# A change to a kernel

A Trainium2 kernel in Tile for eight cores. Each change is traced through the code before it is run; then its result is given, and at the end why.

## The reference

~~~python
import jax, jax.numpy as jnp
from jax import lax
import numpy as np
D_MODEL = 1024
BATCH = 1
SEQ = 512
DEPTH = 2
N_MIXERS = 2
CHUNK = 64
RMS_EPS = 1e-6
RWKV_HEAD = 64
RWKV_HEADS = D_MODEL // RWKV_HEAD
DECAY_LORA = max(32, int(round(1.8 * D_MODEL ** 0.5 / 32)) * 32)
A_LORA = max(32, int(round(1.8 * D_MODEL ** 0.5 / 32)) * 32)
GATE_LORA = max(32, int(round(0.6 * D_MODEL ** 0.8 / 32)) * 32)
GN_EPS = 64e-5
N_SHIFT_MIX = 6
SGU_BLOCK = 128
D_SGU = D_MODEL
SGU_GROUPS = 8
SGU_GROUP_DIM = D_SGU // SGU_GROUPS
LN_EPS = 1e-5
D_FF = -(-8 * D_MODEL // (3 * 256)) * 256
N_A = (DEPTH + 1) // N_MIXERS + (0 if N_MIXERS == 2 else 0)
N_B = DEPTH // N_MIXERS
kernel_name = "rwkv7_sgu_interleaved_sandwich_trunk"
def _rmsnorm(x, g):
    x32 = x.astype(jnp.float32)
    y = x32 * lax.rsqrt(jnp.mean(x32 * x32, axis=-1, keepdims=True) + RMS_EPS)
    return (y * g.astype(jnp.float32)).astype(x.dtype)
def _token_shift(x):
    return jnp.pad(x[:, :-1], ((0, 0), (1, 0), (0, 0)))
def _rwkv7_scan(r, w, k, v, a, b):
    B, T, H, N = r.shape
    def step(S, inp):
        r_t, w_t, k_t, v_t, a_t, b_t = inp
        sa = jnp.einsum('bhij,bhj->bhi', S, a_t)
        S = (S * w_t[:, :, None, :]
             + sa[..., None] * b_t[:, :, None, :]
             + v_t[..., None] * k_t[:, :, None, :])
        y = jnp.einsum('bhij,bhj->bhi', S, r_t)
        return S, y
    xs = tuple(jnp.moveaxis(t, 1, 0) for t in (r, w, k, v, a, b))
    S0 = jnp.zeros((B, H, N, N), jnp.float32)
    _, y = lax.scan(step, S0, xs)
    return jnp.moveaxis(y, 0, 1)
def _rwkv7_time_mix(x, mix, w_rkv, w0, w1, w2, a0, a1, a2, g1, g2,
                    k_k, k_a, r_k, gn_w, gn_b, w_o):
    B, T, D = x.shape
    H, N = RWKV_HEADS, RWKV_HEAD
    f32 = jnp.float32
    xx = _token_shift(x) - x
    xs = x[None] + xx[None] * mix[:, None, None, :]
    r, k, v = jnp.einsum('cbtd,cde->cbte', xs[:3], w_rkv)
    xw, xa, xg = xs[3], xs[4], xs[5]
    w_raw = (w0 + jnp.tanh(xw @ w1) @ w2).astype(f32)
    w_log = -jax.nn.softplus(-w_raw) - 0.5
    decay = jnp.exp(-jnp.exp(w_log))
    a = jax.nn.sigmoid(a0 + (xa @ a1) @ a2)
    g = jax.nn.sigmoid(xg @ g1) @ g2
    heads = lambda t: t.reshape(B, T, H, N).astype(f32)
    kk = heads(k * k_k)
    kk = kk / jnp.maximum(jnp.sqrt(jnp.sum(kk * kk, axis=-1, keepdims=True)), 1e-12)
    k = k * (1.0 + (a - 1.0) * k_a)
    r_h, k_h, v_h, a_h = heads(r), heads(k), heads(v), heads(a)
    y = _rwkv7_scan(r_h, decay.reshape(B, T, H, N), k_h, v_h, -kk, kk * a_h)
    mu = jnp.mean(y, axis=-1, keepdims=True)
    var = jnp.mean(jnp.square(y - mu), axis=-1, keepdims=True)
    y = (y - mu) * lax.rsqrt(var + GN_EPS)
    y = y * gn_w.reshape(H, N).astype(f32) + gn_b.reshape(H, N).astype(f32)
    y = y + jnp.sum(r_h * k_h * r_k.astype(f32), axis=-1, keepdims=True) * v_h
    y = y.reshape(B, T, D).astype(x.dtype)
    return (y * g) @ w_o
def _sgu_mixer(x, w_in, b_in, ln_w, ln_b, ws, bs, w_out):
    B, T, D = x.shape
    h = jax.nn.gelu(x @ w_in + b_in, approximate=False)
    u, v = jnp.split(h, 2, axis=-1)
    v32 = v.astype(jnp.float32)
    mu = jnp.mean(v32, axis=-1, keepdims=True)
    var = jnp.mean(jnp.square(v32 - mu), axis=-1, keepdims=True)
    v = ((v32 - mu) * lax.rsqrt(var + LN_EPS) * ln_w.astype(jnp.float32)
         + ln_b.astype(jnp.float32)).astype(x.dtype)
    n_blk = T // SGU_BLOCK
    vb = v.reshape(B, n_blk, SGU_BLOCK, SGU_GROUPS, SGU_GROUP_DIM)
    chunk_id = jnp.arange(SGU_BLOCK) // CHUNK
    mask = chunk_id[None, :] <= chunk_id[:, None]
    ws_m = jnp.where(mask[None], ws, jnp.zeros((), ws.dtype))
    s = jnp.einsum('gij,bnjgc->bnigc', ws_m, vb) + bs.T[None, None, :, :, None]
    s = s.reshape(B, T, D_SGU)
    return (u * s) @ w_out
def _swiglu(x, w_gate, w_up, w_down):
    return (jax.nn.silu(x @ w_gate) * (x @ w_up)) @ w_down
def setup_float32(seed: int = 0) -> dict:
    key = jax.random.key(0)
    ks = jax.random.split(key, 32)
    D = D_MODEL
    nrm = lambda k, shape, scale: jax.random.normal(k, shape, jnp.float32) * scale
    return {
        "x": nrm(ks[0], (BATCH, SEQ, D), 1.0),
        "norm_gains": 1.0 + nrm(ks[1], (DEPTH, 4, D), 0.1),
        "rwkv_mix": jax.random.uniform(ks[2], (N_A, N_SHIFT_MIX, D), jnp.float32),
        "rwkv_w_rkv": nrm(ks[3], (N_A, 3, D, D), D ** -0.5),
        "rwkv_w0": jax.random.uniform(ks[4], (N_A, D), jnp.float32, -6.5, -1.5),
        "rwkv_w1": nrm(ks[5], (N_A, D, DECAY_LORA), D ** -0.5),
        "rwkv_w2": nrm(ks[6], (N_A, DECAY_LORA, D), 0.5 * DECAY_LORA ** -0.5),
        "rwkv_a0": nrm(ks[7], (N_A, D), 0.1),
        "rwkv_a1": nrm(ks[8], (N_A, D, A_LORA), D ** -0.5),
        "rwkv_a2": nrm(ks[9], (N_A, A_LORA, D), 0.5 * A_LORA ** -0.5),
        "rwkv_g1": nrm(ks[10], (N_A, D, GATE_LORA), D ** -0.5),
        "rwkv_g2": nrm(ks[11], (N_A, GATE_LORA, D), GATE_LORA ** -0.5),
        "rwkv_k_k": 0.85 + nrm(ks[12], (N_A, D), 0.05),
        "rwkv_k_a": 1.0 + nrm(ks[13], (N_A, D), 0.05),
        "rwkv_r_k": -0.04 + nrm(ks[14], (N_A, RWKV_HEADS, RWKV_HEAD), 0.02),
        "rwkv_gn_w": 1.0 + nrm(ks[15], (N_A, D), 0.1),
        "rwkv_gn_b": nrm(ks[16], (N_A, D), 0.02),
        "rwkv_w_o": nrm(ks[17], (N_A, D, D), D ** -0.5),
        "sgu_w_in": nrm(ks[18], (N_B, D, 2 * D_SGU), D ** -0.5),
        "sgu_b_in": nrm(ks[19], (N_B, 2 * D_SGU), 0.02),
        "sgu_ln_w": 1.0 + nrm(ks[20], (N_B, D_SGU), 0.1),
        "sgu_ln_b": nrm(ks[21], (N_B, D_SGU), 0.02),
        "sgu_ws": nrm(ks[22], (N_B, SGU_GROUPS, SGU_BLOCK, SGU_BLOCK), SGU_BLOCK ** -0.5),
        "sgu_bs": 1.0 + nrm(ks[23], (N_B, SGU_GROUPS, SGU_BLOCK), 0.1),
        "sgu_w_out": nrm(ks[24], (N_B, D_SGU, D), D_SGU ** -0.5),
        "ffn_w_gate": nrm(ks[25], (DEPTH, D, D_FF), D ** -0.5),
        "ffn_w_up": nrm(ks[26], (DEPTH, D, D_FF), D ** -0.5),
        "ffn_w_down": nrm(ks[27], (DEPTH, D_FF, D), D_FF ** -0.5),
    }
def reference_float32(x, norm_gains,
              rwkv_mix, rwkv_w_rkv, rwkv_w0, rwkv_w1, rwkv_w2, rwkv_a0, rwkv_a1, rwkv_a2,
              rwkv_g1, rwkv_g2, rwkv_k_k, rwkv_k_a, rwkv_r_k, rwkv_gn_w, rwkv_gn_b, rwkv_w_o,
              sgu_w_in, sgu_b_in, sgu_ln_w, sgu_ln_b, sgu_ws, sgu_bs, sgu_w_out,
              ffn_w_gate, ffn_w_up, ffn_w_down):
    for i in range(DEPTH):
        j = i // N_MIXERS
        h = _rmsnorm(x, norm_gains[i, 0])
        if i % N_MIXERS == 0:
            h = _rwkv7_time_mix(h, rwkv_mix[j], rwkv_w_rkv[j], rwkv_w0[j], rwkv_w1[j],
                                rwkv_w2[j], rwkv_a0[j], rwkv_a1[j], rwkv_a2[j], rwkv_g1[j],
                                rwkv_g2[j], rwkv_k_k[j], rwkv_k_a[j], rwkv_r_k[j],
                                rwkv_gn_w[j], rwkv_gn_b[j], rwkv_w_o[j])
        else:
            h = _sgu_mixer(h, sgu_w_in[j], sgu_b_in[j], sgu_ln_w[j], sgu_ln_b[j],
                           sgu_ws[j], sgu_bs[j], sgu_w_out[j])
        x = x + _rmsnorm(h, norm_gains[i, 1])
        h = _rmsnorm(x, norm_gains[i, 2])
        h = _swiglu(h, ffn_w_gate[i], ffn_w_up[i], ffn_w_down[i])
        x = x + _rmsnorm(h, norm_gains[i, 3])
    return x
_drawn_inputs = setup_float32
def setup_float32(seed=0):
    import zlib
    import numpy as np
    out = dict(_drawn_inputs(seed))
    spreads = {}
    factors = {'rwkv_w1': 3.001,
     'rwkv_w2': 2.974,
     'rwkv_gn_b': 2.967,
     'sgu_b_in': 4.129,
     'sgu_ln_b': 7.808}
    for name, (base, spread) in spreads.items():
        noise = np.random.default_rng([zlib.crc32(name.encode()), seed]).standard_normal(out[name].shape)
        drawn = base * np.exp(spread * noise) if base else spread * noise
        out[name] = __import__('jax').numpy.asarray(drawn.astype(out[name].dtype))
    for name, factor in factors.items():
        out[name] = (out[name] * factor).astype(out[name].dtype)
    return out
def setup_inputs():
    return {k: jnp.asarray(v).astype(jnp.bfloat16) for k, v in setup_float32(0).items()}
def reference(**inputs):
    out = reference_float32(**{k: v.astype(jnp.float32) for k, v in inputs.items()})
    return jax.tree.map(lambda v: v.astype(jnp.bfloat16), out)
~~~

## The kernel

This version passes the check below. Parts that the changes do not touch are left out, as marked.

~~~python
import math
import ml_dtypes
import numpy as np
from concourse import mybir
import concourse.bass as bass
F32 = mybir.dt.float32
BF = mybir.dt.bfloat16
AF = mybir.ActivationFunctionType
OP = mybir.AluOpType
ALL = ("core_a", "core_b", "hbm")
GROUPS = [list(range(8))]
def input_shard_spec():
    return {
        "x": (None, ALL, None),
        "rwkv_w_rkv": (None, None, None, ALL),
        "rwkv_w0": (None, ALL),
        "rwkv_w2": (None, None, ALL),
        "rwkv_a0": (None, ALL),
        "rwkv_a2": (None, None, ALL),
        "rwkv_g2": (None, None, ALL),
        "rwkv_k_k": (None, ALL),
        "rwkv_k_a": (None, ALL),
# ... lines 23 to 33 left out
def kernel(tc, ins, outs):
    nc = tc.nc
    out = outs[0]
    V, S, PE, PL, SP = nc.vector, nc.scalar, nc.tensor, nc.gpsimd, nc.sync
    LAM = math.exp(-0.5)
    from contextlib import ExitStack
    with tc.sbuf_pool(name="sb", bufs=1) as pool, tc.psum_pool(name="ps", bufs=8) as pp, ExitStack() as es:
# ... lines 41 to 43 left out
        def sb(shape, dt=BF, name=None, tag=None):
            cnt[0] += 1
            name = name or f"t{cnt[0]}"
            return cur[0].tile(shape, dt, name=name, tag=tag or name)
        def keep(shape, dt=BF, name=None):
            return pool.tile(shape, dt, name=name)
        def ps(shape=(128, 512), dt=F32):
            cnt[0] += 1
            return pp.tile(list(shape), dt, name=f"ps{cnt[0]}", tag="ps")
        LNE, SIG, SIL, GEL = "natural_log_exp_and_others", "sigmoid_and_others", "silu_and_others", "gelu_and_others"
        SETOF = {AF.Ln: LNE, AF.Exp: LNE, AF.Sigmoid: SIG, AF.Tanh: SIG, AF.Silu: SIL, AF.Gelu: GEL}
        tstate = {"set": None, "last": None, "pre": None}
        def nosync(a, b, why):
            tc.add_manual_dep(a.ins, b.ins.name, mybir.DependencyInfo(mybir.DependencyClass.NoSync, mybir.DependencyReason.DATA), reason=why)
        def table(name):
            p_ = S.preload_act_table_set(name)
            for q_ in tstate["last"] or []:
                nosync(p_, q_, "table order")
            tstate.update(set=name, last=[p_], pre=p_)
        def act(o, i, f, **kw):
            if f in SETOF and SETOF[f] != tstate["set"]:
                table(SETOF[f])
            r_ = S.activation(o, i, f, **kw)
            if f in SETOF:
                nosync(r_, tstate["pre"], "table set")
                tstate["last"].append(r_)
            return r_
        sched = {mybir.EngineType.PE, mybir.EngineType.Activation, mybir.EngineType.DVE, mybir.EngineType.Pool}
        with tc.manual_schedule(engines=sched):
# ... lines 73 to 109 left out
            cen = sb([128, 128], name="cen")
# ... lines 111 to 113 left out
            cmask = sb([128, 256], name="cmask")
            V.memset(cmask[:], 1.0)
            V.memset(cmask[:].rearrange("p (c t) -> p c t", t=64)[:, :, 0:1], 0.0)
            epsg = sb([128, 1], F32, name="epsg")
            V.memset(epsg[:], 64e-5)
            epsl = keep([128, 1], F32, name="epsl")
            V.memset(epsl[:], 1e-5)
            kbias = sb([128, 1], F32, name="kbias")
            V.memset(kbias[:], 0.5 * 20 * math.log(2.0))
            tab = np.zeros((128, 10, 64), np.float32)
            t64 = np.arange(64)
            for li, b in enumerate([1, 2, 4, 8, 16, 32]):
                m_ = ((t64[:, None] // b) % 2 == 1) & (t64[None, :] // b == t64[:, None] // b - 1)
                tab[:, li, :] = np.tile(m_, (2, 1))
            tab[:, 0, :] *= -1.0
            tab[:, 6, :] = -np.tile(tab[0:64, 0, :].T, (2, 1))
            tab[:, 7, :] = -np.tile(t64[:, None] < t64[None, :], (2, 1)).astype(np.float32)
            tab[:, 8, :] = np.tile(t64[:, None] <= t64[None, :], (2, 1))
            tab[:, 9, :] = np.tile(np.eye(64), (2, 1))
            tabd = nc.inline_tensor(np.ascontiguousarray(tab.reshape(128, 640).astype(ml_dtypes.bfloat16)))
            lvm = sb([128, 10, 64], name="lvm")
# ... lines 135 to 149 left out
            PL.memset(wz[:], 0.0)
            def warm(n):
                pz_ = ps()
                for _ in range(n):
                    PE.matmul(pz_[:], lhsT=ones[:], rhs=wz[:], start=True, stop=True)
            def v3(ap):
                return ap.rearrange("p (k t) -> p k t", t=64)
            def square_of(z):
                sq = sb([128, 512])
                act(sq[:], z, AF.Square)
                return sq
# ... lines 161 to 177 left out
            def postnorm(z, xT, i, n):
# ... lines 179 to 186 left out
                return xn
            def gather(dst, dst_all, src, pat):
                with tc.collective(replica_groups=GROUPS, shared_outs=[dst_all], sems=1) as cc:
                    (recv,) = cc.sems
                    inc = cc.remote_dma_broadcast_einops(dst, src, remote_sem=recv, repeat=pat)
                    cc.wait_inc(recv, inc, acquire=[dst_all])
            def a2a(dst, src, pat):
                with tc.collective(replica_groups=GROUPS, shared_outs=[dst], sems=1) as cc:
                    (recv,) = cc.sems
                    inc = cc.remote_dma_broadcast_einops(dst, src, remote_sem=recv, rearrange=pat)
                    cc.wait_inc(recv, inc, acquire=[dst])
            pc = ps([128, 8, 14], BF)
            for k in range(8):
# ... lines 200 to 205 left out
            def gain(i, n):
                return cols[:, :, i * 4 + n].unsqueeze(2).to_broadcast([128, 8, 64])
# ... lines 208 to 211 left out
            table(SIG)
            def mix_of(eng, m):
                eng.tensor_tensor(um[m][:, :, 2:66], h0[:], mixB[:, m], OP.mult)
                eng.tensor_tensor(dm[m][:, :, 0:64], h0[:], um[m][:, :, 2:66], OP.subtract)
            xs, xa = {}, {}
            def xs_of(eng, m):
                mix_of(eng, m)
                xs[m] = sb([128, 8, 65], name=f"xs{m}")
                eng.tensor_tensor(xs[m][:], dm[m][:, :, 0:65], um[m][:, :, 1:66], OP.add)
                xa[m] = sb([128, 8, 8, 65], name=f"xa{m}")
            lh = sb([128, 3, 65], name="lh")
            lg = sb([128, 3, 8, 65], name="lg")
# ... lines 224 to 237 left out
            with tc.collective(replica_groups=GROUPS, shared_outs=[xa[1][:], lg[:], xa[0][:], xa[2][:]], sems=4) as cc:
                pend = []
                def send(dst, src, i, pat):
                    inc = cc.remote_dma_broadcast_einops(dst, src, remote_sem=cc.sems[i], repeat=pat)
                    pend.append((cc.sems[i], inc, dst))
# ... lines 243 to 250 left out
                for s_, inc, dst in pend:
                    cc.wait_inc(s_, inc, acquire=[dst])
            p = ps([128, 16], BF)
            PE.transpose(p[:], vrow[:], ident[0:16, 0:16])
            vc = keep([128, 16], F32, name="vc")
            act(vc[:], p[:], AF.Copy)
            w0, a0, k_k, k_a, gn_w, gn_b, ln_w, ln_b, r_k = [vc[:, i:i + 1] for i in range(9)]
            xT = keep([128, 512], F32, name="xT0")
            V.tensor_copy(xT[:], px[:])
            oka = sb([128, 1], F32, name="oka")
            V.tensor_scalar(oka[:], k_a, -1.0, 1.0, OP.mult, OP.add)
            blkrk = sb([128, 128], name="blkrk")
            V.tensor_scalar(blkrk[:], blk[:], r_k, None, OP.mult)
            def m3(m):
                return m.unsqueeze(1).to_broadcast([128, 4, 64])
            HR = [slice(0, 64), slice(64, 128)]
            G2 = range(2)
            def fix(eng, t):
                eng.tensor_tensor(t[:, :, 1:8, 0], t[:, :, 1:8, 0], t[:, :, 0:7, 64], OP.add)
            def proj(c, g):
                t = ps([128, 256])
                for k in range(8):
                    PE.matmul(t[:], lhsT=wr[:, c * 8 + k, :], rhs=xa[c][:, k, 4 * g:4 * g + 4, 0:64], start=(k == 0), stop=(k == 7))
                return t
            def f2(t):
                return t.rearrange("p c t -> p (c t)")
            pk, kkr, ksq, ssm = ([None] * 2 for _ in range(4))
            en, rn, kk, aen, At, Bt, ka, kp, Kt, rt, Rt, rk, pr, pv, vt = ([None] * 2 for _ in range(15))
            sg = [sb([128, 256], F32) for g in G2]
            ag = [sb([128, 256]) for g in G2]
            cs = [sb([128, 256], F32) for g in G2]
            def pairs(dst, lhs, rhs, start=True):
                for c in range(4):
                    for r in HR:
                        PE.matmul(dst[r, c, :], lhsT=lhs(r, c), rhs=rhs(r, c), start=start, stop=True, skip_group_check=not start)
            fix(V, xa[1])
            for g in G2:
                pk[g] = proj(1, g)
            fix(V, lg)
            lw_ = sb([64, 8, 64], name="lw_")
            act(lw_[:], lg[0:64, 0, :, 0:64], AF.Tanh)
            for g in G2:
                kkr[g] = sb([128, 256])
                V.tensor_scalar(kkr[g][:], pk[g][:], k_k, None, OP.mult)
                ksq[g] = sb([128, 256])
                V.tensor_tensor(ksq[g][:], kkr[g][:], kkr[g][:], OP.mult)
            pw_, pa_ = ps(), ps()
            PE.matmul(pw_[:], lhsT=wa2[0:64, :], rhs=lw_[:], start=True, stop=True)
            PE.matmul(pa_[:], lhsT=wa2[64:128, :], rhs=lg[64:128, 0, :, 0:64], start=True, stop=True)
            for g in G2:
# ... lines 301 to 304 left out
            for g in G2:
                pss = ps([128, 256])
                PE.matmul(pss[:], lhsT=blk[:], rhs=ksq[g][:], start=True, stop=True)
                ssm[g] = sb([128, 256], F32)
                V.tensor_scalar(ssm[g][:], pss[:], 1e-24, None, OP.max)
            for g in G2:
                V.tensor_tensor_scan(cs[g][:], cmask[:], sg[g][:], 0.0, OP.mult, OP.add)
            for g in G2:
                ka[g] = sb([128, 256])
                V.tensor_scalar(ka[g][:], ag[g][:], k_a, oka[:], OP.mult, OP.add)
                kp[g] = sb([128, 256])
                V.tensor_tensor(kp[g][:], pk[g][:], ka[g][:], OP.mult)
            fix(PL, xa[0])
            for g in G2:
                pr[g] = proj(0, g)
                act(ssm[g][:], ssm[g][:], AF.Ln, scale=float(2 ** 20))
                rn[g] = sb([128, 256])
                act(rn[g][:], ssm[g][:], AF.Exp, scale=-0.5, bias=kbias[:])
                en[g] = sb([128, 256])
                act(en[g][:], cs[g][:], AF.Exp, scale=LAM)
                act(ep[g][:, :, 1:65], v3(cs[g][:]), AF.Exp, scale=-LAM)
                kk[g] = sb([128, 256])
                V.tensor_tensor(kk[g][:], kkr[g][:], rn[g][:], OP.mult)
                aen[g] = sb([128, 256])
                V.tensor_tensor(aen[g][:], ag[g][:], en[g][:], OP.mult)
                Bt[g] = sb([128, 4, 64])
                V.tensor_tensor(f2(Bt[g][:]), kk[g][:], aen[g][:], OP.mult)
                At[g] = sb([128, 4, 64])
                V.tensor_tensor(At[g][:], v3(kk[g][:]), ep[g][:, :, 0:64], OP.mult)
            gh = sb([128, 2, 8, 64], name="gh")
            for g in G2:
                rt[g] = sb([128, 256])
                act(rt[g][:], pr[g][:], AF.Copy)
            act(gh[:, 0], lg[:, 1, :, 0:64], AF.Sigmoid)
            act(gh[0:32, 1], lg[0:32, 2, :, 0:64], AF.Sigmoid)
            table(LNE)
            LT = [sb([128, 4, 64]) for g in G2]
            X, XT, pX, pXT, pLT, pz, Z = ([None] * 2 for _ in range(7))
            dg, MT, QT, KD, VV, RA, RU, BD, PT = ([sb([128, 4, 64], name=f"{n}{g}") for g in G2]
                                                  for n in ("dg", "MT", "QT", "KD", "VV", "RA", "RU", "BD", "PT"))
            for g in G2:
                pL, pLT[g] = ps([128, 4, 64]), ps([128, 4, 64])
                pairs(pLT[g], lambda r, c: Bt[g][r, c, :], lambda r, c: At[g][r, c, :])
                pairs(pL, lambda r, c: At[g][r, c, :], lambda r, c: Bt[g][r, c, :])
                V.tensor_tensor(LT[g][:], pLT[g][:], m3(lvm[:, 7, :]), OP.mult)
                X[g] = sb([128, 4, 64], name=f"X0_{g}")
                XT[g] = sb([128, 4, 64], name=f"XT0_{g}")
                V.tensor_tensor(X[g][:], pL[:], m3(lvm[:, 0, :]), OP.mult)
                V.tensor_tensor(X[g][:], X[g][:], m3(id64), OP.add)
                PL.tensor_tensor(dg[g][:], ep[g][:, :, 64:65].to_broadcast([128, 4, 64]), m3(id64), OP.mult)
                V.tensor_tensor(XT[g][:], LT[g][:], m3(lvm[:, 6, :]), OP.mult)
                V.tensor_tensor(XT[g][:], XT[g][:], m3(id64), OP.add)
            fix(PL, xa[2])
            def evac(dst, lhs, rhs, mask=None):
                pt = ps([128, 4, 64])
                pairs(pt, lhs, rhs)
                if mask is None:
                    act(dst[:], pt[:], AF.Copy)
                else:
                    V.tensor_tensor(dst[:], pt[:], m3(lvm[:, mask, :]), OP.mult)
            def f_kr(g):
                Kt[g] = sb([128, 4, 64])
                V.tensor_tensor(f2(Kt[g][:]), kp[g][:], en[g][:], OP.mult)
                Rt[g] = sb([128, 4, 64])
                V.tensor_tensor(Rt[g][:], v3(rt[g][:]), ep[g][:, :, 1:65], OP.mult)
                rk[g] = sb([128, 256])
                PL.tensor_tensor(rk[g][:], rt[g][:], kp[g][:], OP.mult)
            def f_v(g):
                pv[g] = proj(2, g)
                vt[g] = sb([128, 4, 64])
                act(f2(vt[g][:]), pv[g][:], AF.Copy)
            def f_ra(g):
                evac(RA[g], lambda r, c: At[g][r, c, :], lambda r, c: nid[r, r])
            def f_mt(g):
                evac(MT[g], lambda r, c: Kt[g][r, c, :], lambda r, c: At[g][r, c, :], 7)
            def f_vv(g):
                evac(VV[g], lambda r, c: vt[g][r, c, :], lambda r, c: cen[r, r])
            def f_bd(g):
                evac(BD[g], lambda r, c: Bt[g][r, c, :], lambda r, c: dg[g][r, c, :])
            def f_kd(g):
                evac(KD[g], lambda r, c: Kt[g][r, c, :], lambda r, c: dg[g][r, c, :])
            def f_pt(g):
                evac(PT[g], lambda r, c: Bt[g][r, c, :], lambda r, c: Rt[g][r, c, :], 8)
            def f_qt(g):
                evac(QT[g], lambda r, c: Kt[g][r, c, :], lambda r, c: Rt[g][r, c, :], 8)
            def f_ru(g):
                evac(RU[g], lambda r, c: MT[g][r, c, :], lambda r, c: VV[g][r, c, :])
            gg = sb([128, 512])
            gb = sb([128, 512])
            gw = sb([128, 512])
            def f_gg(g):
                pg = ps([128, 256])
                o = slice(g * 256, g * 256 + 256)
                PE.matmul(pg[:], lhsT=g2[:, 0, :], rhs=gh[:, 0, 4 * g:4 * g + 4, :], start=True, stop=False)
                PE.matmul(pg[:], lhsT=g2[0:32, 1, :], rhs=gh[0:32, 1, 4 * g:4 * g + 4, :], start=False, stop=True)
                act(gg[:, o], pg[:], AF.Copy)
            def f_gb(g):
                pb = ps([128, 256])
                o = slice(g * 256, g * 256 + 256)
                PE.matmul(pb[:], lhsT=blkrk[:], rhs=rk[g][:], start=True, stop=True)
                V.tensor_tensor(gb[:, o], pb[:], f2(vt[g][:]), OP.mult)
                PL.tensor_scalar(gb[:, o], gb[:, o], gn_b, None, OP.add)
                PL.tensor_tensor(gb[:, o], gb[:, o], gg[:, o], OP.mult)
                PL.tensor_scalar(gw[:, o], gg[:, o], gn_w, None, OP.mult)
            fills = {1: ([f_kr, f_ra], [f_v]), 2: ([f_mt, f_gg], [f_kd, f_pt]), 3: ([f_vv], [f_bd, f_gb]), 4: ([f_ru], [f_qt]), 5: ([], [])}
            for li in range(1, 6):
                for g in G2:
                    pz[g] = ps([128, 4, 64])
                    Z[g] = sb([128, 4, 64], name=f"Z{li}_{g}")
                    pairs(pz[g], lambda r, c: LT[g][r, c, :], lambda r, c: X[g][r, c, :])
                    if li == 1:
                        pX[g], pXT[g] = ps([128, 4, 64]), ps([128, 4, 64])
                        PE.matmul(f2(pX[g][:]), lhsT=ident[:], rhs=f2(X[g][:]), start=True, stop=True, skip_group_check=True)
                        PE.matmul(f2(pXT[g][:]), lhsT=ident[:], rhs=f2(XT[g][:]), start=True, stop=True, skip_group_check=True)
                for g in G2:
                    V.tensor_tensor(Z[g][:], pz[g][:], m3(lvm[:, li, :]), OP.mult)
                for f in fills[li][0]:
                    for g in G2:
                        f(g)
                for g in G2:
                    XTo = XT[g]
                    if li < 5:
                        pairs(pX[g], lambda r, c: XTo[r, c, :], lambda r, c: Z[g][r, c, :], start=False)
                        X[g] = sb([128, 4, 64], name=f"X{li}_{g}")
                        act(X[g][:], pX[g][:], AF.Copy)
                    pairs(pXT[g], lambda r, c: Z[g][r, c, :], lambda r, c: XTo[r, c, :], start=False)
                    XT[g] = sb([128, 4, 64], name=f"XT{li}_{g}")
                    act(XT[g][:], pXT[g][:], AF.Copy)
                for f in fills[li][1]:
                    for g in G2:
                        f(g)
            PhT = sb([128, 8, 64], name="PhT")
            GT = sb([128, 8, 64], name="GT")
            pS = ps([128, 7, 64])
            pY, W, U = [None] * 2, [None] * 2, [None] * 2
            acc = dict(start=False, skip_group_check=True)
            PE.matmul(pS[:, 0:4, :], lhsT=zer[:], rhs=cmask[:], start=True, stop=True, skip_group_check=True)
            PE.matmul(pS[:, 4:7, :], lhsT=zer[:], rhs=cmask[:, 0:192], start=True, stop=True, skip_group_check=True)
            for c in range(7):
                for r in HR:
                    PE.matmul(pS[r, c, :], lhsT=KD[c // 4][r, c % 4, :], rhs=VV[c // 4][r, c % 4, :], stop=False, **acc)
            pwW = [ps([128, 4, 64]) for g in G2]
            pwU = [ps([128, 4, 64]) for g in G2]
            for g in G2:
                pairs(pwU[g], lambda r, c: XT[g][r, c, :], lambda r, c: RU[g][r, c, :])
                pairs(pwW[g], lambda r, c: XT[g][r, c, :], lambda r, c: RA[g][r, c, :])
                W[g] = sb([128, 4, 64], name=f"W{g}")
                U[g] = sb([128, 4, 64], name=f"U{g}")
                V.tensor_copy(U[g][:], pwU[g][:])
                act(W[g][:], pwW[g][:], AF.Copy)
            for g in G2:
                gs = slice(g * 4, g * 4 + 4)
                for c in range(4):
                    for r in HR:
                        if g * 4 + c < 7:
                            PE.matmul(pS[r, g * 4 + c, :], lhsT=BD[g][r, c, :], rhs=U[g][r, c, :], stop=(g + c == 0), **acc)
                pPh = ps([128, 4, 64])
                pairs(pPh, lambda r, c: W[g][r, c, :], lambda r, c: BD[g][r, c, :])
                V.tensor_tensor(PhT[:, gs, :], pPh[:], dg[g][:], OP.add)
            for g in G2:
                gs = slice(g * 4, g * 4 + 4)
                pG = ps([128, 4, 64])
                pairs(pG, lambda r, c: W[g][r, c, :], lambda r, c: PT[g][r, c, :])
                V.tensor_tensor(GT[:, gs, :], pG[:], Rt[g][:], OP.add)
            for g in G2:
                pY[g] = ps([128, 4, 64])
                PE.matmul(f2(pY[g][:]), lhsT=zer[:], rhs=cmask[:], start=True, stop=True, skip_group_check=True)
            def y_local(g):
                for c in range(4):
                    for r in HR:
                        PE.matmul(pY[g][r, c, :], lhsT=U[g][r, c, :], rhs=PT[g][r, c, :], stop=False, **acc)
                        PE.matmul(pY[g][r, c, :], lhsT=VV[g][r, c, :], rhs=QT[g][r, c, :], stop=(g + c == 0), **acc)
            ST = sb([128, 7, 64], name="ST")
            y4 = sb([128, 512], name="y4")
            yt, rsv = [None] * 2, [None] * 2
            def norm_a(g):
                o = slice(g * 256, g * 256 + 256)
                pYf = f2(pY[g][:])
                ysq = sb([128, 256])
                act(ysq[:], pYf, AF.Square)
                pvar = ps([128, 256])
                PE.matmul(pvar[:], lhsT=blk[:], rhs=ysq[:], start=True, stop=True)
                lnv = sb([128, 256], F32)
                act(lnv[:], pvar[:], AF.Ln, bias=epsg[:], scale=1.0 / 64)
                rsv[g] = sb([128, 256])
                act(rsv[g][:], lnv[:], AF.Exp, scale=-0.5)
                yt[g] = sb([128, 256])
                V.tensor_tensor(yt[g][:], pYf, gw[:, o], OP.mult)
            def norm_b(g):
                o = slice(g * 256, g * 256 + 256)
                V.tensor_tensor(yt[g][:], yt[g][:], rsv[g][:], OP.mult)
                V.tensor_tensor(y4[:, o], yt[g][:], gb[:, o], OP.add)
            for c in range(7):
                V.tensor_copy(ST[:, c, :], pS[:, c, :])
                for r in HR:
                    if c < 6:
                        PE.matmul(pS[r, c + 1, :], lhsT=PhT[r, c + 1, :], rhs=ST[r, c, :], stop=True, **acc)
                for r in HR:
                    PE.matmul(pY[(c + 1) // 4][r, (c + 1) % 4, :], lhsT=ST[r, c, :], rhs=GT[r, c + 1, :], stop=True, **acc)
                if c < 2:
                    y_local(c)
                if c == 4:
                    norm_a(0)
            norm_a(1)
            norm_b(0)
            norm_b(1)
# ... lines 511 to 523 left out
        def load_ffn(i):
            for wt, nm in ((wgt, "ffn_w_gate"), (wup, "ffn_w_up")):
                src = ins[nm][i].rearrange("(p k) e -> p k e", p=128)
                for q in range(2):
                    SP.dma_start(wt[i][:, 4 * q:4 * q + 4, :], src[:, 4 * q:4 * q + 4, :])
            d = ins["ffn_w_down"][i]
            SP.dma_start(wdn[i][:, 0:2, :], d[0:256, :].rearrange("(k p) e -> p k e", p=128))
            SP.dma_start(wdn[i][0:96, 2, :], d[256:352, :])
# ... lines 532 to 547 left out
        wgt.append(sb([128, 8, 352], name="wg1"))
        wup.append(sb([128, 8, 352], name="wu1"))
        wdn.append(sb([128, 3, 1024], name="wd1"))
        wz2 = sb([128, 512], name="wz2")
        def warm(n):
            p_ = ps()
            for _ in range(n):
                PE.matmul(p_[:], lhsT=ones[:], rhs=wz2[:], start=True, stop=True)
        def bc(ap, n=4):
            return ap.unsqueeze(1).to_broadcast([128, n, 64])
        def halves(t):
            return [t[:, 0:4], t[:, 4:8]]
# ... lines 560 to 564 left out
            G2 = sb([128, 8, 128], tag="G2")
# ... lines 566 to 574 left out
        def prep_sum(P):
            pm = ps([128, 64])
            for k in range(8):
                PE.matmul(pm[:], lhsT=ones[:], rhs=P[5][:, k * 64:(k + 1) * 64], start=(k == 0), stop=(k == 7))
            V.tensor_copy(P[4][:], pm[:])
        def rsqrt_of(s, square=False):
            ln = sb([128, 64], F32)
            act(ln[:], s[:], AF.Ln, bias=eps6[:], scale=1.0 / 1024)
# ... lines 583 to 589 left out
        KP = ((0, 2), (2, 2), (4, 4))
# ... lines 591 to 621 left out
        def residual_x(z, rs, xT, i, n):
            t = sb([128, 8, 64], F32, tag="t")
            for f in range(2):
                V.tensor_tensor(halves(t)[f], z[f][:], gain(i, n)[:, 4 * f:4 * f + 4], OP.mult)
            PL.tensor_tensor(t[:], t[:], bc(rs[:], 8), OP.mult)
            xn = sb([128, 512], F32, tag=f"xn{(i * 2 + n // 2) % 2}")
            PL.tensor_tensor(xn[:], t[:].rearrange("p k t -> p (k t)"), xT[:], OP.add)
            return xn
        def gather2(h, nm):
            hx = [sb([128, nk, 512], name=f"{nm}{q}", tag=f"{nm[:2]}{q}") for q, (_, nk) in enumerate(KP)]
            with tc.collective(replica_groups=GROUPS, shared_outs=[t[:] for t in hx], sems=len(KP)) as cc:
                inc = [cc.remote_dma_broadcast_einops(hx[q][:], h[q][:], remote_sem=cc.sems[q], repeat="R p k t -> S p k (R t)")
                       for q in range(len(KP))]
                for q in range(len(KP)):
                    cc.wait_inc(cc.sems[q], inc[q], acquire=[hx[q][:]])
            return [hx[q][:, k, :] for q, (_, nk) in enumerate(KP) for k in range(nk)]
        def out_proj(w, src):
            z = [ps([128, 4, 64]) for _ in range(2)]
            for d in range(8):
                for k in range(8):
                    PE.matmul(z[d // 4][:, d % 4, :], lhsT=w[:, k, d::8], rhs=src[:, k, :], start=(k == 0), stop=(k == 7))
            return z
        MT_ = ((0, 128), (128, 128), (256, 96))
# ... lines 645 to 647 left out
            def mm(m, j, ks):
                o, n = MT_[m]
                for k in ks:
                    PE.matmul(pgu[m, j][0:n, :], lhsT=(wgt, wup)[j][i][:, k, o:o + n], rhs=hx[k], start=(k == 0), stop=(k == 7))
# ... lines 652 to 679 left out
        PIECES = ((0, 4), (4, 2), (6, 2))
# ... lines 681 to 686 left out
                def mm(d, ms):
                    for m in ms:
                        ac, n = acts[m]
                        PE.matmul(pd[d][:], lhsT=wdn[i][0:n, m, d::8], rhs=ac[0:n, :], start=(m == 0), stop=(m == 2))
# ... lines 691 to 713 left out
        with tc.manual_schedule(engines=sched):
            V.memset(wz2[:], 0.0)
            P = prep(xT, 0, 1, 0, 2)
# ... lines 717 to 730 left out
            P = prep(xT, 0, 3, 1, 0)
# ... lines 732 to 760 left out
            P = prep(xT, 1, 1, 1, 2)
# ... lines 762 to 846 left out
~~~

## The check

Each version is built for the chip and then run in the instruction-level simulator with its race detector on. The run must end, and the outputs must be finite and agree with the reference within bounds. A version can fail by a data race, a semaphore race, a deadlock, NaN or inf, wrong values, a read of memory that it has not written, or a refusal by the build. The simulator fills memory that was never written with NaN and refuses most reads of bytes that still belong to an earlier tile. Tile gives a tile its slot at its first write; tiles of one tag take their slots in the order in which the code first writes them, while other ready work may be reordered; a deadlock over slots is found when the kernel is built.

## Change 1, to the kernel above

~~~diff
--- before.py
+++ after.py
@@ -118,8 +118,6 @@
             V.memset(epsg[:], 64e-5)
             epsl = keep([128, 1], F32, name="epsl")
             V.memset(epsl[:], 1e-5)
-            kbias = sb([128, 1], F32, name="kbias")
-            V.memset(kbias[:], 0.5 * 20 * math.log(2.0))
             tab = np.zeros((128, 10, 64), np.float32)
             t64 = np.arange(64)
             for li, b in enumerate([1, 2, 4, 8, 16, 32]):
@@ -257,6 +255,8 @@
             w0, a0, k_k, k_a, gn_w, gn_b, ln_w, ln_b, r_k = [vc[:, i:i + 1] for i in range(9)]
             xT = keep([128, 512], F32, name="xT0")
             V.tensor_copy(xT[:], px[:])
+            kks = sb([128, 1], F32, name="kks")
+            V.tensor_scalar(kks[:], k_k, 1024.0, None, OP.mult)
             oka = sb([128, 1], F32, name="oka")
             V.tensor_scalar(oka[:], k_a, -1.0, 1.0, OP.mult, OP.add)
             blkrk = sb([128, 128], name="blkrk")
@@ -275,7 +275,7 @@
             def f2(t):
                 return t.rearrange("p c t -> p (c t)")
             pk, kkr, ksq, ssm = ([None] * 2 for _ in range(4))
-            en, rn, kk, aen, At, Bt, ka, kp, Kt, rt, Rt, rk, pr, pv, vt = ([None] * 2 for _ in range(15))
+            en, rn, kk, aen, At, Bt, ka, kp, Kt, rt, Rt, pr, pv, vt = ([None] * 2 for _ in range(14))
             sg = [sb([128, 256], F32) for g in G2]
             ag = [sb([128, 256]) for g in G2]
             cs = [sb([128, 256], F32) for g in G2]
@@ -291,7 +291,7 @@
             act(lw_[:], lg[0:64, 0, :, 0:64], AF.Tanh)
             for g in G2:
                 kkr[g] = sb([128, 256])
-                V.tensor_scalar(kkr[g][:], pk[g][:], k_k, None, OP.mult)
+                V.tensor_scalar(kkr[g][:], pk[g][:], kks[:], None, OP.mult)
                 ksq[g] = sb([128, 256])
                 V.tensor_tensor(ksq[g][:], kkr[g][:], kkr[g][:], OP.mult)
             pw_, pa_ = ps(), ps()
@@ -306,7 +306,7 @@
                 pss = ps([128, 256])
                 PE.matmul(pss[:], lhsT=blk[:], rhs=ksq[g][:], start=True, stop=True)
                 ssm[g] = sb([128, 256], F32)
-                V.tensor_scalar(ssm[g][:], pss[:], 1e-24, None, OP.max)
+                V.tensor_scalar(ssm[g][:], pss[:], 1e-24 * 2.0 ** 20, None, OP.max)
             for g in G2:
                 V.tensor_tensor_scan(cs[g][:], cmask[:], sg[g][:], 0.0, OP.mult, OP.add)
             for g in G2:
@@ -314,61 +314,82 @@
                 V.tensor_scalar(ka[g][:], ag[g][:], k_a, oka[:], OP.mult, OP.add)
                 kp[g] = sb([128, 256])
                 V.tensor_tensor(kp[g][:], pk[g][:], ka[g][:], OP.mult)
+            warm(5)
             fix(PL, xa[0])
+            fix(PL, xa[2])
             for g in G2:
                 pr[g] = proj(0, g)
-                act(ssm[g][:], ssm[g][:], AF.Ln, scale=float(2 ** 20))
+            LT = [sb([128, 4, 64]) for g in G2]
+            X, XT, XX, pX, pLT, pL, pz, Z = ([None] * 2 for _ in range(8))
+            dg, MT, QT, KD, VV, RA, RU, BD, PT = ([sb([128, 4, 64], name=f"{n}{g}") for g in G2]
+                                                  for n in ("dg", "MT", "QT", "KD", "VV", "RA", "RU", "BD", "PT"))
+            def exps(g):
+                act(ssm[g][:], ssm[g][:], AF.Ln)
                 rn[g] = sb([128, 256])
-                act(rn[g][:], ssm[g][:], AF.Exp, scale=-0.5, bias=kbias[:])
+                act(rn[g][:], ssm[g][:], AF.Exp, scale=-0.5)
                 en[g] = sb([128, 256])
                 act(en[g][:], cs[g][:], AF.Exp, scale=LAM)
                 act(ep[g][:, :, 1:65], v3(cs[g][:]), AF.Exp, scale=-LAM)
+            def ab_a(g):
                 kk[g] = sb([128, 256])
                 V.tensor_tensor(kk[g][:], kkr[g][:], rn[g][:], OP.mult)
                 aen[g] = sb([128, 256])
                 V.tensor_tensor(aen[g][:], ag[g][:], en[g][:], OP.mult)
+            def ab_b(g):
                 Bt[g] = sb([128, 4, 64])
                 V.tensor_tensor(f2(Bt[g][:]), kk[g][:], aen[g][:], OP.mult)
                 At[g] = sb([128, 4, 64])
                 V.tensor_tensor(At[g][:], v3(kk[g][:]), ep[g][:, :, 0:64], OP.mult)
-            gh = sb([128, 2, 8, 64], name="gh")
-            for g in G2:
-                rt[g] = sb([128, 256])
-                act(rt[g][:], pr[g][:], AF.Copy)
-            act(gh[:, 0], lg[:, 1, :, 0:64], AF.Sigmoid)
-            act(gh[0:32, 1], lg[0:32, 2, :, 0:64], AF.Sigmoid)
-            table(LNE)
-            LT = [sb([128, 4, 64]) for g in G2]
-            X, XT, pX, pXT, pLT, pz, Z = ([None] * 2 for _ in range(7))
-            dg, MT, QT, KD, VV, RA, RU, BD, PT = ([sb([128, 4, 64], name=f"{n}{g}") for g in G2]
-                                                  for n in ("dg", "MT", "QT", "KD", "VV", "RA", "RU", "BD", "PT"))
-            for g in G2:
-                pL, pLT[g] = ps([128, 4, 64]), ps([128, 4, 64])
+            def scores(g):
+                pLT[g], pL[g] = ps([128, 4, 64]), ps([128, 4, 64])
                 pairs(pLT[g], lambda r, c: Bt[g][r, c, :], lambda r, c: At[g][r, c, :])
-                pairs(pL, lambda r, c: At[g][r, c, :], lambda r, c: Bt[g][r, c, :])
+                pairs(pL[g], lambda r, c: At[g][r, c, :], lambda r, c: Bt[g][r, c, :])
+            def init_a(g):
                 V.tensor_tensor(LT[g][:], pLT[g][:], m3(lvm[:, 7, :]), OP.mult)
-                X[g] = sb([128, 4, 64], name=f"X0_{g}")
-                XT[g] = sb([128, 4, 64], name=f"XT0_{g}")
-                V.tensor_tensor(X[g][:], pL[:], m3(lvm[:, 0, :]), OP.mult)
-                V.tensor_tensor(X[g][:], X[g][:], m3(id64), OP.add)
-                PL.tensor_tensor(dg[g][:], ep[g][:, :, 64:65].to_broadcast([128, 4, 64]), m3(id64), OP.mult)
-                V.tensor_tensor(XT[g][:], LT[g][:], m3(lvm[:, 6, :]), OP.mult)
-                V.tensor_tensor(XT[g][:], XT[g][:], m3(id64), OP.add)
-            fix(PL, xa[2])
-            def evac(dst, lhs, rhs, mask=None):
+                XX[g] = sb([128, 2, 4, 64], name=f"X0_{g}")
+                X[g], XT[g] = XX[g][:, 0], XX[g][:, 1]
+                V.tensor_tensor(X[g], pL[g][:], m3(lvm[:, 0, :]), OP.mult)
+            def init_b(g):
+                V.tensor_tensor(X[g], X[g], m3(id64), OP.add)
+            def init_c(g):
+                V.tensor_tensor(XT[g], LT[g][:], m3(lvm[:, 6, :]), OP.mult)
+                V.tensor_tensor(XT[g], XT[g], m3(id64), OP.add)
+            def load_x(g):
+                pX[g] = ps([128, 2, 4, 64])
+                PE.matmul(pX[g][:].rearrange("p a c t -> p (a c t)"), lhsT=ident[:], rhs=XX[g][:].rearrange("p a c t -> p (a c t)"),
+                          start=True, stop=True, skip_group_check=True)
+            def z_mm(g):
+                pz[g] = ps([128, 4, 64])
+                pairs(pz[g], lambda r, c: LT[g][r, c, :], lambda r, c: X[g][r, c, :])
+            def z_mask(g, li):
+                Z[g] = sb([128, 4, 64], name=f"Z{li}_{g}")
+                V.tensor_tensor(Z[g][:], pz[g][:], m3(lvm[:, li, :]), OP.mult)
+            def x_up(g, li):
+                pairs(pX[g][:, 0], lambda r, c: XT[g][r, c, :], lambda r, c: Z[g][r, c, :], start=False)
+                X[g] = sb([128, 4, 64], name=f"X{li}_{g}")[:]
+                act(X[g], pX[g][:, 0], AF.Copy)
+            def xt_up(g, li):
+                XTo = XT[g]
+                pairs(pX[g][:, 1], lambda r, c: Z[g][r, c, :], lambda r, c: XTo[r, c, :], start=False)
+                XT[g] = sb([128, 4, 64], name=f"XT{li}_{g}")[:]
+                act(XT[g], pX[g][:, 1], AF.Copy)
+            def evac(dst, lhs, rhs, mask=None, eng=None):
                 pt = ps([128, 4, 64])
                 pairs(pt, lhs, rhs)
-                if mask is None:
+                if mask is not None:
+                    V.tensor_tensor(dst[:], pt[:], m3(lvm[:, mask, :]), OP.mult)
+                elif eng is V:
+                    V.tensor_copy(dst[:], pt[:])
+                else:
                     act(dst[:], pt[:], AF.Copy)
-                else:
-                    V.tensor_tensor(dst[:], pt[:], m3(lvm[:, mask, :]), OP.mult)
             def f_kr(g):
                 Kt[g] = sb([128, 4, 64])
                 V.tensor_tensor(f2(Kt[g][:]), kp[g][:], en[g][:], OP.mult)
                 Rt[g] = sb([128, 4, 64])
                 V.tensor_tensor(Rt[g][:], v3(rt[g][:]), ep[g][:, :, 1:65], OP.mult)
-                rk[g] = sb([128, 256])
                 PL.tensor_tensor(rk[g][:], rt[g][:], kp[g][:], OP.mult)
+            def f_dg(g):
+                PL.tensor_tensor(dg[g][:], ep[g][:, :, 64:65].to_broadcast([128, 4, 64]), m3(id64), OP.mult)
             def f_v(g):
                 pv[g] = proj(2, g)
                 vt[g] = sb([128, 4, 64])
@@ -378,7 +399,7 @@
             def f_mt(g):
                 evac(MT[g], lambda r, c: Kt[g][r, c, :], lambda r, c: At[g][r, c, :], 7)
             def f_vv(g):
-                evac(VV[g], lambda r, c: vt[g][r, c, :], lambda r, c: cen[r, r])
+                evac(VV[g], lambda r, c: vt[g][r, c, :], lambda r, c: cen[r, r], eng=V)
             def f_bd(g):
                 evac(BD[g], lambda r, c: Bt[g][r, c, :], lambda r, c: dg[g][r, c, :])
             def f_kd(g):
@@ -406,75 +427,105 @@
                 PL.tensor_scalar(gb[:, o], gb[:, o], gn_b, None, OP.add)
                 PL.tensor_tensor(gb[:, o], gb[:, o], gg[:, o], OP.mult)
                 PL.tensor_scalar(gw[:, o], gg[:, o], gn_w, None, OP.mult)
-            fills = {1: ([f_kr, f_ra], [f_v]), 2: ([f_mt, f_gg], [f_kd, f_pt]), 3: ([f_vv], [f_bd, f_gb]), 4: ([f_ru], [f_qt]), 5: ([], [])}
-            for li in range(1, 6):
-                for g in G2:
-                    pz[g] = ps([128, 4, 64])
-                    Z[g] = sb([128, 4, 64], name=f"Z{li}_{g}")
-                    pairs(pz[g], lambda r, c: LT[g][r, c, :], lambda r, c: X[g][r, c, :])
-                    if li == 1:
-                        pX[g], pXT[g] = ps([128, 4, 64]), ps([128, 4, 64])
-                        PE.matmul(f2(pX[g][:]), lhsT=ident[:], rhs=f2(X[g][:]), start=True, stop=True, skip_group_check=True)
-                        PE.matmul(f2(pXT[g][:]), lhsT=ident[:], rhs=f2(XT[g][:]), start=True, stop=True, skip_group_check=True)
-                for g in G2:
-                    V.tensor_tensor(Z[g][:], pz[g][:], m3(lvm[:, li, :]), OP.mult)
-                for f in fills[li][0]:
-                    for g in G2:
-                        f(g)
-                for g in G2:
-                    XTo = XT[g]
-                    if li < 5:
-                        pairs(pX[g], lambda r, c: XTo[r, c, :], lambda r, c: Z[g][r, c, :], start=False)
-                        X[g] = sb([128, 4, 64], name=f"X{li}_{g}")
-                        act(X[g][:], pX[g][:], AF.Copy)
-                    pairs(pXT[g], lambda r, c: Z[g][r, c, :], lambda r, c: XTo[r, c, :], start=False)
-                    XT[g] = sb([128, 4, 64], name=f"XT{li}_{g}")
-                    act(XT[g][:], pXT[g][:], AF.Copy)
-                for f in fills[li][1]:
-                    for g in G2:
-                        f(g)
-            PhT = sb([128, 8, 64], name="PhT")
-            GT = sb([128, 8, 64], name="GT")
-            pS = ps([128, 7, 64])
-            pY, W, U = [None] * 2, [None] * 2, [None] * 2
+            rk = [sb([128, 256]) for g in G2]
+            gh = sb([128, 2, 8, 64], name="gh")
+            exps(0)
+            ab_a(0)
+            ab_b(0)
+            scores(0)
+            f_dg(0)
+            exps(1)
+            ab_a(1)
+            ab_b(1)
+            scores(1)
+            for g in G2:
+                rt[g] = sb([128, 256])
+                act(rt[g][:], pr[g][:], AF.Copy)
+            act(gh[:, 0], lg[:, 1, :, 0:64], AF.Sigmoid)
+            act(gh[0:32, 1], lg[0:32, 2, :, 0:64], AF.Sigmoid)
+            table(LNE)
+            f_dg(1)
+            init_a(0)
+            init_b(0)
+            z_mm(0)
+            f_v(0)
+            init_c(0)
+            load_x(0)
+            init_a(1)
+            init_b(1)
+            z_mm(1)
+            z_mask(0, 1)
+            f_v(1)
+            init_c(1)
+            load_x(1)
+            z_mask(1, 1)
+            fills = {1: [(f_kr, 0), (f_kr, 1), (f_ra, 0), (f_ra, 1), (f_mt, 0), (f_mt, 1)],
+                     2: [(f_vv, 0), (f_vv, 1), (f_kd, 0), (f_kd, 1), (f_pt, 0), (f_pt, 1)],
+                     3: [(f_bd, 0), (f_bd, 1), (f_gg, 0), (f_gb, 0), (f_gg, 1), (f_gb, 1)],
+                     4: [(f_ru, 0), (f_qt, 0), (f_ru, 1), (f_qt, 1)]}
+            for li in range(1, 5):
+                x_up(0, li)
+                x_up(1, li)
+                xt_up(0, li)
+                z_mm(0)
+                xt_up(1, li)
+                z_mm(1)
+                z_mask(0, li + 1)
+                z_mask(1, li + 1)
+                for f, g in fills[li]:
+                    f(g)
+            PhT = [sb([128, 4, 64], name=f"PhT{g}") for g in G2]
+            GT = [sb([128, 4, 64], name=f"GT{g}") for g in G2]
+            pS, pY, W, U, pwU, pwW = ([None] * 2 for _ in range(6))
             acc = dict(start=False, skip_group_check=True)
-            PE.matmul(pS[:, 0:4, :], lhsT=zer[:], rhs=cmask[:], start=True, stop=True, skip_group_check=True)
-            PE.matmul(pS[:, 4:7, :], lhsT=zer[:], rhs=cmask[:, 0:192], start=True, stop=True, skip_group_check=True)
-            for c in range(7):
-                for r in HR:
-                    PE.matmul(pS[r, c, :], lhsT=KD[c // 4][r, c % 4, :], rhs=VV[c // 4][r, c % 4, :], stop=False, **acc)
-            pwW = [ps([128, 4, 64]) for g in G2]
-            pwU = [ps([128, 4, 64]) for g in G2]
-            for g in G2:
+            ST = sb([128, 7, 64], name="ST")
+            for g in G2:
+                xt_up(g, 5)
+            for g in G2:
+                n = 4 - g
+                pS[g] = ps([128, n, 64])
+                PE.matmul(pS[g][:], lhsT=zer[:], rhs=cmask[:, 0:64 * n], start=True, stop=True, skip_group_check=True)
+                for c in range(n):
+                    for r in HR:
+                        PE.matmul(pS[g][r, c, :], lhsT=KD[g][r, c, :], rhs=VV[g][r, c, :], stop=False, **acc)
+            def wu(g):
+                pwU[g], pwW[g] = ps([128, 4, 64]), ps([128, 4, 64])
                 pairs(pwU[g], lambda r, c: XT[g][r, c, :], lambda r, c: RU[g][r, c, :])
                 pairs(pwW[g], lambda r, c: XT[g][r, c, :], lambda r, c: RA[g][r, c, :])
                 W[g] = sb([128, 4, 64], name=f"W{g}")
                 U[g] = sb([128, 4, 64], name=f"U{g}")
                 V.tensor_copy(U[g][:], pwU[g][:])
                 act(W[g][:], pwW[g][:], AF.Copy)
-            for g in G2:
-                gs = slice(g * 4, g * 4 + 4)
-                for c in range(4):
+            def bdu(g):
+                for c in range(4 - g):
                     for r in HR:
-                        if g * 4 + c < 7:
-                            PE.matmul(pS[r, g * 4 + c, :], lhsT=BD[g][r, c, :], rhs=U[g][r, c, :], stop=(g + c == 0), **acc)
-                pPh = ps([128, 4, 64])
-                pairs(pPh, lambda r, c: W[g][r, c, :], lambda r, c: BD[g][r, c, :])
-                V.tensor_tensor(PhT[:, gs, :], pPh[:], dg[g][:], OP.add)
-            for g in G2:
-                gs = slice(g * 4, g * 4 + 4)
-                pG = ps([128, 4, 64])
-                pairs(pG, lambda r, c: W[g][r, c, :], lambda r, c: PT[g][r, c, :])
-                V.tensor_tensor(GT[:, gs, :], pG[:], Rt[g][:], OP.add)
-            for g in G2:
+                        PE.matmul(pS[g][r, c, :], lhsT=BD[g][r, c, :], rhs=U[g][r, c, :], stop=(g + c == 0), **acc)
+            pPh, pG = [None] * 2, [None] * 2
+            def phi_mm(g):
+                pPh[g] = ps([128, 4, 64])
+                pairs(pPh[g], lambda r, c: W[g][r, c, :], lambda r, c: BD[g][r, c, :])
+            def phi_add(g):
+                V.tensor_tensor(PhT[g][:], pPh[g][:], dg[g][:], OP.add)
+            def g_mm(g):
+                pG[g] = ps([128, 4, 64])
+                pairs(pG[g], lambda r, c: W[g][r, c, :], lambda r, c: PT[g][r, c, :])
+            def g_add(g):
+                V.tensor_tensor(GT[g][:], pG[g][:], Rt[g][:], OP.add)
+            def y_local(g):
                 pY[g] = ps([128, 4, 64])
                 PE.matmul(f2(pY[g][:]), lhsT=zer[:], rhs=cmask[:], start=True, stop=True, skip_group_check=True)
-            def y_local(g):
                 for c in range(4):
                     for r in HR:
                         PE.matmul(pY[g][r, c, :], lhsT=U[g][r, c, :], rhs=PT[g][r, c, :], stop=False, **acc)
                         PE.matmul(pY[g][r, c, :], lhsT=VV[g][r, c, :], rhs=QT[g][r, c, :], stop=(g + c == 0), **acc)
-            ST = sb([128, 7, 64], name="ST")
+            def st_copy(c):
+                V.tensor_copy(ST[:, c, :], pS[c // 4][:, c % 4, :])
+            def s_step(c):
+                for r in HR:
+                    PE.matmul(pS[(c + 1) // 4][r, (c + 1) % 4, :], lhsT=PhT[(c + 1) // 4][r, (c + 1) % 4, :], rhs=ST[r, c, :], stop=True, **acc)
+            def y_step(c):
+                for r in HR:
+                    PE.matmul(pY[(c + 1) // 4][r, (c + 1) % 4, :], lhsT=ST[r, c, :], rhs=GT[(c + 1) // 4][r, (c + 1) % 4, :], stop=True, **acc)
             y4 = sb([128, 512], name="y4")
             yt, rsv = [None] * 2, [None] * 2
             def norm_a(g):
@@ -494,17 +545,40 @@
                 o = slice(g * 256, g * 256 + 256)
                 V.tensor_tensor(yt[g][:], yt[g][:], rsv[g][:], OP.mult)
                 V.tensor_tensor(y4[:, o], yt[g][:], gb[:, o], OP.add)
-            for c in range(7):
-                V.tensor_copy(ST[:, c, :], pS[:, c, :])
-                for r in HR:
-                    if c < 6:
-                        PE.matmul(pS[r, c + 1, :], lhsT=PhT[r, c + 1, :], rhs=ST[r, c, :], stop=True, **acc)
-                for r in HR:
-                    PE.matmul(pY[(c + 1) // 4][r, (c + 1) % 4, :], lhsT=ST[r, c, :], rhs=GT[r, c + 1, :], stop=True, **acc)
-                if c < 2:
-                    y_local(c)
-                if c == 4:
-                    norm_a(0)
+            wu(0)
+            wu(1)
+            bdu(0)
+            phi_mm(0)
+            phi_add(0)
+            st_copy(0)
+            bdu(1)
+            phi_mm(1)
+            s_step(0)
+            phi_add(1)
+            st_copy(1)
+            g_mm(0)
+            s_step(1)
+            g_add(0)
+            st_copy(2)
+            g_mm(1)
+            s_step(2)
+            y_local(0)
+            g_add(1)
+            st_copy(3)
+            s_step(3)
+            for c in range(3):
+                y_step(c)
+            st_copy(4)
+            s_step(4)
+            norm_a(0)
+            y_local(1)
+            st_copy(5)
+            s_step(5)
+            y_step(3)
+            y_step(4)
+            y_step(5)
+            st_copy(6)
+            y_step(6)
             norm_a(1)
             norm_b(0)
             norm_b(1)
~~~

### Trace

1. Hunks in order.
 - `kbias` and its memset go.
 - `kks` [128,1] F32 = `k_k`*1024 is added.
 - `rk` leaves the None tuple (15 names become 14).
 - `kkr` scales by `kks`; the floor of `ssm` becomes `1e-24 * 2.0 ** 20`.
 - `warm(5)` is added and `fix(PL, xa[2])` moves up. Ln/Exp lose scale and bias, and the setup becomes functions. X and XT share an SBUF tile `XX` and one PSUM bank `pX`.
 - `evac` gains `eng`; `f_vv` evacuates on V.
 - The level loop is rotated (`z_mm`/`z_mask` one level ahead). `pS` splits into 4- and 3-column tiles; `PhT` and `GT` split per g.
 - The chunk scan is written out by hand.

2. Normalisation. Previously Ln took `ssm * 2**20` and Exp added `0.5*20*ln 2`, giving ssm^-0.5. Now `kkr` is 1024 times larger, so `ksq` and `pss` carry 2^20 and `act(ssm[g][:], ssm[g][:], AF.Ln)` sees the same argument as before. `rn` is 2^-10 of its old value, and `kk = kkr*rn` restores the factor. The floor 1e-24 is scaled likewise. `kkr` has only two printed consumers, `ksq` and `kk`, and both are covered. Lines 301 to 304 are not printed. A scale by a power of two leaves bf16 mantissas unchanged. Values agree.

3. New names. `kks` is written by V from `vc` before the first `kkr`, and is an F32 [P,1] scalar, which VectorE reads. `f_kr` closes over `rk`; `rk = [sb([128, 256]) for g in G2]` runs before any fill calls it. `kbias` has no remaining printed reader. `pL`, `XX` and `pLT` are in the eight-name list `X, XT, XX, pX, pLT, pL, pz, Z`. `n = 4 - g` only overwrites a local; the printed later uses of `n` are parameters or rebindings.

4. Early `fix(PL, xa[2])`. Does the data arrive first? `cc.wait_inc(s_, inc, acquire=[dst])` runs over all of `pend` before this point, and `xa[2][:]` is in `shared_outs`. Its reader `f_v` comes later. `proj(0, g)` depends only on `fix(PL, xa[0])`.

5. Activation sets. `exps(0)` starts with Ln, and `act` calls `table(LNE)` if another set is current; `exps(1)` stays in LNE. The two Sigmoids into `gh` switch to SIG, then `table(LNE)` returns. Copy and Square are not in `SETOF`. Every load precedes its functions, and `nosync` keeps them bound.

6. Setup order. `exps(0)` writes `rn`, `en` and `ep`; `ab_a` and `ab_b` read them; `scores(0)` reads `Bt` and `At`. `init_a` reads `pLT` and `pL`, makes LT and `X = XX[:,0]`; `init_b` adds the identity; `z_mm` needs only LT and X. `init_c` fills `XX[:,1]` before `load_x` reads all of XX. No half of XX is read unwritten.

7. Shared bank `pX`. The tile is 2*4*64 = 512 fp32 = 2048 bytes, exactly one bank, and `load_x` writes it with one N=512 start matmul. The Trainium skill (PSUM) says a start clears the bank's bits and then sets those written, and a matmul without it adds where set. All later `pairs(..., start=False)` therefore add. No second start falls on this bank.

8. Does ScalarE's read of `pX[:,0]` meet PE's writes to `pX[:,1]`? Both are in one bank, where the skill's PSUM page makes concurrent access an error. They are one tile, and Tile serialises same-bank pairs of two engines within a tensor. Code order is x_up matmuls, ACT copy, xt_up matmuls, ACT copy; each waits on the one before. The waits point backwards only, so there is no cycle.

9. Level recurrence by hand.
 - Before the loop: Z1 = mask1(LT'X0).
 - li=1: `x_up` adds XT0'Z1; `xt_up` takes `XTo` = XT0 and Z1; `z_mm` uses X1; `z_mask(g, 2)` makes Z2.
 - li=3 ends with Z4 from X3.
 - li=4 makes X4, XT4 and Z5.
 - `xt_up(g, 5)` forms XT5 from XT4 and Z5; no X5 is needed, as before.
 Z is replaced only after both users of its level have been issued. Names `X1..4`, `XT1..5`, `Z1..5` are distinct per g.

10. Fill dependencies. Level 1: `f_kr` gives Kt, Rt and rk before `f_mt`; `rt` was copied earlier. Level 2: `f_vv` needs vt from `f_v`; `f_kd` needs dg from `f_dg`; `f_pt` needs Rt. Level 3: `f_gg(g)` precedes `f_gb(g)`, which reads gg, rk and vt. Level 4: `f_ru` reads MT and VV. `V.tensor_copy(dst[:], pt[:])` is a PSUM read with an SBUF write on VectorE, legal.

11. PSUM slots, eight, counted as tiles whose last access is still ahead in code order.
 - `pr0`, `pr1` plus four score tiles: 6; the rt copies drop it to 4.
 - `init_a(0)`: 2; `z_mm(0)` 3; `pv` 4 then 3; `load_x(0)` 4; `init_a(1)` 2; `z_mm(1)` 3.
 - Loop: `pX0`, `pX1`, `pz0`, `pz1` = 4; each fill adds at most one after the masks.
 - Tail: `pS0`, `pS1` plus at most `pwU`, `pwW` = 4; around `y_local(0)`: pS0, pS1, pG1, pY0 = 4.
 - At `warm(5)`, pk, pw_, pa_ and pss have their printed readers earlier; the sigmoids reading pw_ and pa_ fall in the unprinted 301 to 304.
 The printed tiles never exceed 6, and no allocation waits on a later instruction.

12. `pS` split. g=0: n=4, zero rhs `cmask[:, 0:256]`; g=1: n=3, `cmask[:, 0:192]`. Each bank gets one start covering all its columns, then KD·VV and BD·U without a start. The global columns are 0..3 and 4..6, seven in all, matching `c // 4, c % 4` for c = 0..6.

13. Scan by hand.
 - c=0: `bdu(0)` and `phi_add(0)` precede `st_copy(0)` and `s_step(0)`, which writes pS[0] column 1 with PhT[0] column 1.
 - c=3: `s_step(3)` writes pS[1] column 0 with PhT[1] column 0; `bdu(1)` and `phi_add(1)` are already issued.
 - c=5: `s_step(5)` writes pS[1] column 2; `st_copy(6)` reads it; there is no `s_step(6)`.
 Each ST column is written once and read afterwards.

14. Outputs. `y_local(0)` zeroes pY[0] before `y_step(0..2)` write columns 1..3; GT[0] came from `g_add(0)`. Is `norm_a(0)` too early? Column 0 takes no state term, and columns 1..3 are complete, so it is not. `y_local(1)` precedes `y_step(3)` through `y_step(6)`, covering columns 0..3 of pY[1], and then `norm_a(1)`. The start in `y_local` comes before any accumulation in its bank, so no partial sum is overwritten.

15. `warm(5)` uses `ones` and `wz`; `PL.memset(wz[:], 0.0)` is printed, while the write to `ones` is in unprinted lines. Its result is never read. SBUF growth is a few bytes, so no sum is needed.

16. Weighing. No printed line yields a fault. The riskiest new access is the shared `pX` bank, closed by the one full-bank start in `load_x` and Tile's same-bank ordering; next is the hand-ordered scan, closed column by column in steps 13 and 14. The forecast is that the version passes.

Verdict before the run: it passes the check (chance of passing: 90 in 100).

### Result

The version passed the check.

## Why change 1 passed

A near version gave wrong values:

~~~text
AssertionError: relative error 1.585921e-01 > 2e-2
assert 0.15859213579252604 < 0.02
~~~

From that version to this one (the hunks that bear on the fault; one other is left out):

~~~diff
--- before.py
+++ after.py
@@ -347,16 +347,16 @@
             def init_a(g):
                 V.tensor_tensor(LT[g][:], pLT[g][:], m3(lvm[:, 7, :]), OP.mult)
-                X[g] = sb([128, 4, 64], name=f"X0_{g}")
-                V.tensor_tensor(X[g][:], pL[g][:], m3(lvm[:, 0, :]), OP.mult)
+                XX[g] = sb([128, 2, 4, 64], name=f"X0_{g}")
+                X[g], XT[g] = XX[g][:, 0], XX[g][:, 1]
+                V.tensor_tensor(X[g], pL[g][:], m3(lvm[:, 0, :]), OP.mult)
             def init_b(g):
-                V.tensor_tensor(X[g][:], X[g][:], m3(id64), OP.add)
+                V.tensor_tensor(X[g], X[g], m3(id64), OP.add)
             def init_c(g):
-                XT[g] = sb([128, 4, 64], name=f"XT0_{g}")
-                V.tensor_tensor(XT[g][:], LT[g][:], m3(lvm[:, 6, :]), OP.mult)
-                V.tensor_tensor(XT[g][:], XT[g][:], m3(id64), OP.add)
+                V.tensor_tensor(XT[g], LT[g][:], m3(lvm[:, 6, :]), OP.mult)
+                V.tensor_tensor(XT[g], XT[g], m3(id64), OP.add)
             def load_x(g):
                 pX[g] = ps([128, 2, 4, 64])
-                PE.matmul(f2(pX[g][:, 0]), lhsT=ident[:], rhs=f2(X[g][:]), start=True, stop=True, skip_group_check=True)
-                PE.matmul(f2(pX[g][:, 1]), lhsT=ident[:], rhs=f2(XT[g][:]), start=True, stop=True, skip_group_check=True)
+                PE.matmul(pX[g][:].rearrange("p a c t -> p (a c t)"), lhsT=ident[:], rhs=XX[g][:].rearrange("p a c t -> p (a c t)"),
+                          start=True, stop=True, skip_group_check=True)
             def z_mm(g):
                 pz[g] = ps([128, 4, 64])
@@ -367,11 +367,11 @@
             def x_up(g, li):
                 pairs(pX[g][:, 0], lambda r, c: XT[g][r, c, :], lambda r, c: Z[g][r, c, :], start=False)
-                X[g] = sb([128, 4, 64], name=f"X{li}_{g}")
-                act(X[g][:], pX[g][:, 0], AF.Copy)
+                X[g] = sb([128, 4, 64], name=f"X{li}_{g}")[:]
+                act(X[g], pX[g][:, 0], AF.Copy)
             def xt_up(g, li):
                 XTo = XT[g]
                 pairs(pX[g][:, 1], lambda r, c: Z[g][r, c, :], lambda r, c: XTo[r, c, :], start=False)
-                XT[g] = sb([128, 4, 64], name=f"XT{li}_{g}")
-                act(XT[g][:], pX[g][:, 1], AF.Copy)
+                XT[g] = sb([128, 4, 64], name=f"XT{li}_{g}")[:]
+                act(XT[g], pX[g][:, 1], AF.Copy)
             def evac(dst, lhs, rhs, mask=None, eng=None):
                 pt = ps([128, 4, 64])
~~~

The place most likely to break was packing X and XT for one group into one PSUM bank. `pX[g] = ps([128, 2, 4, 64])` is 2*4*64 = 512 fp32, 2048 bytes, one whole bank. What keeps it right is the single 512-column matmul in `load_x`, with `rhs=XX[g][:].rearrange("p a c t -> p (a c t)")` and `start=True`: one clear, then the bits of all 512 columns are set, so each later `pairs(..., start=False)` adds.

The near version loaded the halves with two matmuls, `pX[g][:, 0]` then `pX[g][:, 1]`, both `start=True`. The deciding rule is the Trainium skill's PSUM page: a start clears the has_written bits of the whole bank on the written quadrants, not only of its own columns, and keeps the data. The second start therefore cleared the bits of half 0. The first `x_up` without start overwrote X0 with XT0'Z1 instead of adding. X1 lost X0, and every later level inherited that. The message, relative error 1.585921e-01 with no race or NaN, fits; it names no tile, but the differing lines that are shown otherwise only regroup SBUF tiles.

Before change 1, `pX[g]` and `pXT[g]` were separate tiles, so each start had its own bank.

On a chip. No chip run of this version is shown, and a pass in the simulator leaves that open.

The trace in hindsight. The forecast was right. Step 7 decided it: 512 fp32, 2048 bytes, one start for the bank, adds afterwards. Step 8 covers the two engines in that bank. Step 11 holds on the printed lines: each fill takes at most one PSUM tile and reads it out before the next fill, so its bound of 6 stands. No step that the verdict rests on is false. Step 15's SBUF growth of "a few bytes" is nil by the printed diff: `kks` has the shape of the removed `kbias`, and the other new tiles take the place of tiles of the same total size. The pass settles the slot count and the early `fix(PL, xa[2])`. Steps 2, 11 and 15 touched left-out lines (301 to 304, the write of `ones`) and said so.

To carry over. When two accumulators are merged into one PSUM bank, count the `start=True` matmuls on that bank and quadrant: a second start clears the bits of the first half, so its next non-start matmul overwrites instead of adding.
